# A change to a kernel

A Trainium2 kernel in Tile. Each change is traced through the code before it is run; then its result is given, and at the end why.

## The inputs

From the reference program:

~~~python
D_MODEL = 1024
BATCH = 1
SEQ = 512
DEPTH = 1
MIX_WIDTH = D_MODEL
GMLP_WIDTH = MIX_WIDTH // 2
RWKV_WIDTH = MIX_WIDTH - GMLP_WIDTH
HEAD_DIM = 64
GMLP_HEADS = GMLP_WIDTH // HEAD_DIM
RWKV_HEADS = RWKV_WIDTH // HEAD_DIM
CHUNK = 128
DECAY_LORA = 32
ICLR_LORA = 32
GATE_LORA = 96
RWKV_PROJ = 3 * RWKV_WIDTH + DECAY_LORA + ICLR_LORA + GATE_LORA
IN_WIDTH = 2 * GMLP_WIDTH + RWKV_PROJ
N_GROUPS = 4
EXPERTS_PER_GROUP = 8
N_EXPERTS = N_GROUPS * EXPERTS_PER_GROUP
TOP_K = 2
EXPERT_HIDDEN = 512
MOE_BLOCK = 128
RMS_EPS = 1e-6
LN_EPS = 1e-5
GN_EPS = 64e-5
DEPTH_2 = 2
PLE_DIM = 256
N_EVEN = (DEPTH_2 + 1) // 2
N_ODD = DEPTH_2 // 2
SSD_HEADS = 16
SSD_HEAD_DIM = 64
SSD_INNER = SSD_HEADS * SSD_HEAD_DIM
SSD_GROUPS = 2
SSD_HPG = SSD_HEADS // SSD_GROUPS
SSD_STATE = 128
SSD_CONV = 4
SSD_CHUNK = 128
SSD_XBC = SSD_INNER + 2 * SSD_GROUPS * SSD_STATE
SC_DIM = 1024
SC_CONV = 3
MIX_IN = SSD_INNER + SSD_XBC + SSD_HEADS + 3 * SC_DIM
MIX_OUT = SSD_INNER + SC_DIM
def setup_inputs(seed=0):
    out = dict(first_inputs(seed))
    for name, value in second_inputs(seed + 1).items():
        if name != "x":
            out[name + "_2"] = value
    return out
def setup_inputs(seed=0):
    import zlib
    import numpy as np
    out = dict(_drawn_inputs(seed))
    spreads = {}
    factors = {'ada_b': 4.974,
     'norm1_g': 3.462,
     'gmlp_ln_w': 7.621,
     'gmlp_ln_b': 29.05,
     'gmlp_bs': 3.46,
     'rwkv_w2': 6.962,
     'rwkv_a0': 2.727,
     'rwkv_k_k': 26.138,
     'rwkv_k_a': 5.449,
     'rwkv_gn_w': 27.071,
     'rwkv_gn_b': 46.335,
     'norm2_g': 3.524,
     'router_group_b': 8.0,
     'router_expert_b': 22.628,
     'ssd_conv_b_2': 8.0,
     'ssd_d_2': 4.399,
     'ssd_norm_w_2': 29.595,
     'b_qkv_2': 8.0,
     'attn_sinks_2': 8.0,
     'b_o_2': 5.052,
     'b_ple_gate_2': 8.0}
    for name, (base, spread) in spreads.items():
        noise = np.random.default_rng([zlib.crc32(name.encode()), seed]).standard_normal(out[name].shape)
        drawn = base * np.exp(spread * noise) if base else spread * noise
        out[name] = jnp.asarray(drawn.astype(out[name].dtype))
    for name, factor in factors.items():
        out[name] = (out[name] * factor).astype(out[name].dtype)
    return out
~~~

## The kernel

This version passes the check below. Parts that the changes do not touch are left out, as marked.

~~~python
import math
from contextlib import ExitStack
from itertools import zip_longest
import numpy as np
import concourse.bass as bass
import concourse.tile as tile
from concourse import mybir
F32 = mybir.dt.float32
F32R = mybir.dt.float32r
BF16 = mybir.dt.bfloat16
I32 = mybir.dt.int32
U32 = mybir.dt.uint32
AF = mybir.ActivationFunctionType
OP = mybir.AluOpType
AX = mybir.AxisListType
PSUM = bass.MemoryType.PSUM
T = 512
WT = 1024
D = 1024
DC = D // 128
# ... lines 21 to 45 left out
def k_split(n, kk=8):
    return [min(WT // n, kk - k) for k in range(0, kk, WT // n)]
def pack_cols(w, groups):
    out = []
    for g in groups:
        k = 0
        for kt in k_split(len(g), w.shape[0] // 128):
            out.append(w[k * 128:(k + kt) * 128][:, g].reshape(kt, 128, len(g)).transpose(1, 0, 2).reshape(128, -1))
# ... lines 54 to 56 left out
def _const_array(which):
    p = np.arange(128)[:, None]
    q = np.arange(128)[None, :]
    ph, q64 = p % 64, np.arange(64)[None, :]
    row = lambda v: np.broadcast_to(np.asarray(v, np.float32)[None, :], (128, len(v)))
    if which == "c0":
        parts = [("ident", (p == q)), ("ones", np.ones((128, 128))), ("su", (p <= q))]
    elif which == "c1":
        parts = [
            ("bd", (p // 64 == q // 64)),
            ("i64", (ph == q64)),
            ("mu64", (ph < q64)),
            ("mui64", (ph <= q64)),
        ]
        for s in (2, 4, 8, 16, 32):
            parts.append((f"lv{s}", (ph // (2 * s) == q64 // (2 * s)) & (ph % (2 * s) >= s) & (q64 % (2 * s) < s)))
        parts.append(("lv1", ph // 2 == q64 // 2))
        parts.append(("cstart", np.broadcast_to(np.arange(T)[None, :] % 64 != 0, (128, T))))
# ... lines 75 to 95 left out
def lay_out(inp):
# ... lines 97 to 132 left out
    f["rw"] = np.concatenate([a["router_group_w"][0], a["router_expert_w"][0]], axis=1)
# ... lines 134 to 139 left out
    f["rows2"] = np.concatenate([a["ssd_dt_bias_2"], a["ssd_a_log_2"], a["attn_sinks_2"], a["b_qkv_2"][:, 1280:]], axis=1)
# ... lines 141 to 144 left out
    f["pT"] = a["p_2"][:, 0].transpose(0, 2, 1)
# ... lines 146 to 148 left out
class Core:
    def __init__(self, tc, ctx, A):
        self.tc, self.nc, self.A, self.ctx = tc, tc.nc, A, ctx
        nc = self.nc
        pool = lambda **k: ctx.enter_context(tc.tile_pool(**k))
        self.cp = pool(name="cp", bufs=1)
        self.psx = None
        self.pvt = self.cp.tile([128, NPV], F32, name="pvt")
# ... lines 157 to 162 stand in the diff
    def c(self, n):
        w, o, m = CONST[n]
        return self.cst[w][:, o:o + m]
    def pv(self, n, i=None):
        o, m = PV[n]
        return self.pvt[:, o:o + m] if i is None else self.pvt[:, o + i:o + i + 1]
    def open_x(self):
        self.xs = ExitStack()
        self.xp = self.xs.enter_context(self.tc.tile_pool(name="xp", bufs=1, side="right", reuse_waits="tile"))
        self.x = self.xp.tile([128, DC, T], F32, name="x")
    def close_x(self):
        self.xs.close()
    def banks(self, **n):
        if self.psx:
            self.psx.close()
        self.psx = ExitStack()
# ... lines 179 to 193 stand in the diff
        return r, kt, n
    def conv(self, r, kt, n):
        nc = self.nc
        m = kt * n
        hi, lo = self.wtile(self.hip, F32R, "whi"), self.wtile(self.lop, F32R, "wlo")
        nc.scalar.activation(hi[:, :m], r[:, :m], AF.Copy)
        nc.vector.tensor_tensor(lo[:, :m], r[:, :m], hi[:, :m], op=OP.subtract)
        return [(hi[:, i * n:(i + 1) * n], lo[:, i * n:(i + 1) * n]) for i in range(kt)]
    def prep(self, src, kt, n):
        return self.conv(*self.load(src, kt, n))
    def prep_cols(self, w, c0, n, k0=0, kn=None):
        kn = kn or w.shape[0] // 128
        per = WT // n
        out = []
        k = k0
        while k < k0 + kn:
            kt = min(per, k0 + kn - k)
            out += self.prep(w[k * 128:(k + kt) * 128, c0:c0 + n].rearrange("(k p) n -> p k n", p=128), kt, n)
            k += kt
        return out
    def mm3(self, ps, w, xh, xl, start, stop):
        nc = self.nc
        h, l = w
        nc.tensor.matmul(ps, h, xh, start=start, stop=False)
        nc.tensor.matmul(ps, h, xl, start=False, stop=False)
        nc.tensor.matmul(ps, l, xh, start=False, stop=stop)
    def split(self, src, xh, xl):
        self.nc.scalar.activation(xh, src, AF.Copy)
        self.nc.vector.tensor_tensor(xl, src, xh, op=OP.subtract)
    def linear(self, ws, x, evac, k_outer=False):
        n = ws[0][0].shape[1]
        nm = n // 128
        K = len(ws)
        sl = lambda w, m: (w[0][:, m * 128:(m + 1) * 128], w[1][:, m * 128:(m + 1) * 128])
        if k_outer:
            ps = [self.mm() for _ in range(nm)]
            for k in range(K):
                for m in range(nm):
                    self.mm3(ps[m], sl(ws[k], m), *x[k], start=(k == 0), stop=(k == K - 1))
            for m in range(nm):
                evac(m, ps[m])
        else:
            for m in range(nm):
                ps = self.mm()
                for k in range(K):
                    self.mm3(ps, sl(ws[k], m), *x[k], start=(k == 0), stop=(k == K - 1))
                evac(m, ps)
    def rsqrt(self, v, r0, tmp=None):
# ... lines 242 to 246 left out
        else:
            nc.scalar.activation(tmp, r0, AF.Square)
# ... lines 249 to 251 left out
class Weave:
# ... lines 253 to 256 left out
    def add(self, name, gen, after=(), pace=None, lead=0.0):
        self.tasks.append(dict(name=name, gen=gen, after=set(after), ready=None, pace=pace, lead=lead))
    def beat(self, gen, start, period):
        self.beats.append([start, period, gen])
    def then(self, ops):
        at = self.now
        for op in ops.split():
# ... lines 264 to 296 left out
def rms(K, t, xs):
    nc, c = K.nc, K.c
    ss = K.aux()
    for k in range(DC):
        sq = t(k % 2)
        nc.scalar.activation(sq, xs[k], AF.Square)
        nc.tensor.matmul(ss, c("ones"), sq, start=(k == 0), stop=(k == DC - 1))
    v = t(2)
    nc.vector.tensor_scalar(v, ss, 1.0 / D, 1e-6, op0=OP.mult, op1=OP.add)
    return K.rsqrt(v, t(3), t(0))
def first(K, dbg):
# ... lines 308 to 314 stand in the diff
    rw = er.enter_context(tc.tile_pool(name="rw", bufs=1))
    rw2 = er.enter_context(tc.tile_pool(name="rw2", bufs=3))
    rt_ = ExitStack()
    rt = rt_.enter_context(tc.tile_pool(name="rt", bufs=2))
    t = lambda n: rt.tile([128, T], F32, name="s_" + n, bufs=2)
    pvt = K.pvt
    K.const("c1", rw)
    c, pv = K.c, K.pv
    xin = []
    for h in range(2):
        for i in range(4):
            k = 4 * h + i
            xt = act.tile([128, T], F32, name="xl")
            nc.sync.dma_start(xt, A["xT"][128 * k:128 * k + 128, :])
            xin.append(xt)
    mod = K.cp.tile([128, 48], F32, name="mod")
    def ada_half(f):
        acc = rw.tile([128, 512], F32, name="acc")
# ... lines 333 to 346 left out
        for i in range(4):
            nc.tensor.matmul(pm[:, i:i + 1], acc[:, i * 128:(i + 1) * 128], c("ones")[:, :1], start=True, stop=True)
        for i in range(4):
            nc.tensor.matmul(pm[:, 4 + i:5 + i], row[:1, i * 128:(i + 1) * 128], c("ones")[:1, :1],
# ... lines 351 to 354 left out
    def ada_steps(c0, n):
        acc = rw.tile([128, n], F32, name="acc")
# ... lines 357 to 363 left out
        ps = K.aux()
        m = n // 128
        for i in range(m):
            nc.tensor.matmul(ps[:, i:i + 1], acc[:, i * 128:(i + 1) * 128], c("ones")[:, :1], start=True, stop=True)
# ... lines 368 to 370 left out
    def modulate(f):
        G = K.cp.tile([128, 4], F32, name=f"nG{f}")
        nc.vector.scalar_tensor_tensor(G, mod[:, 8 + 4 * f:12 + 4 * f], 1.0, pv("norm1_g")[:, 4 * f:4 * f + 4],
                                       op0=OP.add, op1=OP.mult)
        for i in range(4):
# ... lines 376 to 382 left out
            h.append((xh, xl))
# ... lines 384 to 388 left out
    for g in WIN_GROUPS:
        off.append(off[-1] + len(g) * 8)
    def win_head(i):
        return K.prep(A["w_in"][:, i * WT:(i + 1) * WT].rearrange("p (k n) -> p k n", k=8), 8, 128)
    def win(g):
        n = len(WIN_GROUPS[g])
        ws, o = [], off[g]
        for kt in k_split(n):
            ws += K.prep(A["w_in"][:, o:o + kt * n].rearrange("p (k n) -> p k n", k=kt), kt, n)
            o += kt * n
        return ws
    def wout(m):
        if m < 8:
            o = m * WOUT_A * 128
            return K.prep(A["w_out_a"][:, o:o + WOUT_A * 128].rearrange("p (k n) -> p k n", k=WOUT_A), WOUT_A, 128)
        m -= 8
        return K.prep(A["w_out_b"][m * 128:(m + 1) * 128, None, :], 1, 1024)
# ... lines 406 to 409 left out
    def take():
        while todo and len(made) < AHEAD + 1:
            made.append(todo.pop(0)())
        return made.pop(0)
    omm = rw.tile([128, 14], F32, name="omm")
    o = PV["mu_l0"][0]
    nc.vector.tensor_scalar(omm, pvt[:, o:o + 14], -1.0, 1.0, op0=OP.mult, op1=OP.add)
    oka = rw.tile([128, 4], F32, name="oka")
    nc.vector.tensor_scalar(oka, pv("k_a"), -1.0, 1.0, op0=OP.mult, op1=OP.add)
    def shift(ps, out, name, i):
        col = PV[name][0] + i
        nc.scalar.activation(out, ps, AF.Copy, scale=omm[:, col - o:col - o + 1])
        nc.vector.scalar_tensor_tensor(out[:, 1:], ps[:, :T - 1], pvt[:, col:col + 1], out[:, 1:],
                                       op0=OP.mult, op1=OP.add)
    wa2 = rw.tile([64, 512], F32, name="wa2")
    nc.gpsimd.dma_start(wa2, A["wa2"])
    g2 = rw.tile([128, 512], F32, name="g2")
    nc.gpsimd.memset(g2[:32], 0.0)
    nc.gpsimd.dma_start(g2[32:], A["g2"])
    lx = rw.tile([128, T], F32, name="lx")
    lg = rw.tile([128, T], F32, name="lg")
    heads = [K.mm(), K.mm(), K.aux("inv"), K.aux("ix"), K.aux("it")]
    def head(ms, f, tiles):
        for i in range(4):
            for m in ms:
                w = tiles[m][i] if m < 4 else tiles[m][4 * f + i]
                K.mm3(heads[m], w, *h[4 * f + i], start=(f + i == 0), stop=(f + i == 4))
# ... lines 437 to 440 left out
    for ms in ((0, 1), (2, 3), (4,)):
        if 4 in ms:
            tv = take()
        for _ in head(ms, 0, [t0[:4], t0[4:], t1[:4], t1[4:], tv if 4 in ms else None]):
# ... lines 445 to 449 left out
    tiles = [t0[:4], t0[4:], t1[:4], t1[4:], tv]
# ... lines 451 to 454 left out
    shift(heads[1], lg, "mu_l1", 0)
    nc.scalar.activation(lg, lg, AF.Sigmoid)
    Z = {}
    yT = {}
# ... lines 459 to 461 left out
    for m in range(3):
        Z[0, m] = rt.tile([128, T], F32, name="z_" + "rkv"[m])
        shift(heads[2 + m], Z[0, m], ("mu_r", "mu_k", "mu_v")[m], 0)
    def lin_pair(j):
        for m in range(3):
            ws = take()
            ps = K.mm()
            for k in range(8):
                K.mm3(ps, ws[k], *h[k], start=(k == 0), stop=(k == 7))
                if k < 7:
                    yield (0.64, "", "a0.95 v1.13") if k == 0 else (0.64, "")
            o = rt.tile([128, T], F32, name="z_" + "rkv"[m])
# ... lines 474 to 477 left out
    HS = (slice(0, 64), slice(64, 128))
    CC = [slice(i * 64, (i + 1) * 64) for i in range(8)]
    mb = lambda n, w=8: c(n)[:, None, :].to_broadcast([128, w, 64])
    ST = {}
    def prod(l, r, same=False, bank="aux"):
        ps = K.aux(bank)
# ... lines 484 to 488 left out
        ps = K.aux()
# ... lines 490 to 494 left out
    def rwkv_a(j):
        r, k, v = Z[j, 0], Z[j, 1], Z[j, 2]
        js = slice(j * 128, (j + 1) * 128)
        ps = K.aux()
        nc.tensor.matmul(ps, wa2[:32, js], lx[:32], start=True, stop=True)
        sg = t("sg")
        nc.scalar.activation(sg, ps, AF.Sigmoid, bias=pv("w0", j))
        yield 0.43, "", "a1.85"
        ps = K.aux()
        nc.tensor.matmul(ps, wa2[32:64, js], lx[32:64], start=True, stop=True)
        a = t("a")
        nc.scalar.activation(a, ps, AF.Sigmoid, bias=pv("a0", j))
        kk = t("kk")
        nc.vector.tensor_scalar(kk, k, pv("k_k", j), None, op0=OP.mult)
        sq = t("kt")
        nc.scalar.activation(sq, kk, AF.Square)
# ... lines 511 to 518 left out
        ps = K.aux()
        nc.tensor.matmul(ps, c("bd"), sq, start=True, stop=True)
        nc.vector.tensor_scalar(sq, ps, 1e-24, None, op0=OP.max)
        yield 0.85, "v0.6 v0.6 v0.1 v0.6 v0.6"
        bt = t("bt")
        ri = K.rsqrt(sq, t("e1"), bt)
        e1 = t("cs")
        nc.scalar.activation(e1, dm, AF.Exp, scale=-E05)
        nc.scalar.activation(dm, dm, AF.Exp, scale=E05)
        nc.scalar.activation(sg, sg, AF.Exp, scale=-E05)
        nc.scalar.activation(fc[:, :7], fc[:, :7], AF.Exp, scale=-E05)
# ... lines 530 to 539 left out
        nt = rw.tile([128, T], F32, name="s_nt", bufs=2)
        arb = keep("arb")
        def within(src, oa, orr):
            for hf in range(2):
# ... lines 544 to 550 left out
                fs = slice(hf * 4, hf * 4 + 4)
                nc.vector.tensor_tensor(c8(oa)[:, fs, :], pq[:, :, 0, :], mb("mu64", 4), op=OP.mult)
                nc.vector.tensor_tensor(c8(orr)[:, fs, :], pq[:, :, 1, :], mb("mui64", 4), op=OP.mult)
# ... lines 554 to 556 left out
        nc.scalar.activation(a, a, AF.Identity, scale=pv("k_a", j), bias=oka[:, j:j + 1])
# ... lines 558 to 570 left out
        ps = K.aux()
        nc.tensor.matmul(ps, c("bd"), k2, start=True, stop=True)
        bon = keep("bon")
        nc.vector.tensor_tensor(bon, ps, v, op=OP.mult)
# ... lines 575 to 578 left out
        U, y1 = keep("U"), rw2.tile([128, T], F32, name="q_y1", bufs=4)
# ... lines 580 to 586 left out
    def rwkv_inv(j):
        nt = ST[j]["nt"]
        X, XT = rw.tile([128, T], F32, name="s_X"), keep("XT")
        nc.vector.tensor_tensor(c8(XT), c8(nt), mb("lv1"), op=OP.mult)
        nc.vector.tensor_tensor(c8(XT), c8(XT), mb("i64"), op=OP.add)
        ps = prod(nt, c("i64"), same=True, bank="inv")
# ... lines 593 to 595 left out
        for sz in (2, 4, 8, 16, 32):
            P = rw.tile([128, T], F32, name="s_P")
# ... lines 598 to 634 left out
    def rwkv_out(j):
        q = ST[j]
        art, S, U, arb = q["art"], q["S"], q["U"], q["arb"]
        js = slice(j * 128, (j + 1) * 128)
        py = K.aux()
# ... lines 640 to 648 left out
        nc.vector.tensor_tensor(y, py, y, op=OP.add)
        ps = K.aux()
# ... lines 651 to 653 left out
        sq = rw.tile([128, T], F32, name="o_sq")
        nc.scalar.activation(sq, y, AF.Square)
        ps = K.aux()
        nc.tensor.matmul(ps, c("bd"), sq, start=True, stop=True)
        nc.vector.tensor_scalar(sq, ps, 1.0 / 64, 64e-5, op0=OP.mult, op1=OP.add)
        ri = K.rsqrt(sq, rw.tile([128, T], F32, name="o_ri"))
# ... lines 660 to 663 left out
        ps = K.aux()
        nc.tensor.matmul(ps, g2[:, js], lg, start=True, stop=True)
        nc.vector.tensor_tensor(y, y, ps, op=OP.mult)
    vn = []
    def gmlp_v(q):
        wv = take()
        for b in range(4):
            ps = K.mm()
            bs = slice(b * 128, (b + 1) * 128)
            for k in range(8):
                xh, xl = h[k]
                wh, wl = wv[k]
                nc.tensor.matmul(ps[:, :256], xh[:, bs], wh, start=(k == 0), stop=False)
                nc.tensor.matmul(ps[:, :256], xl[:, bs], wh, start=False, stop=False)
                nc.tensor.matmul(ps[:, :256], xh[:, bs], wl, start=False, stop=(k == 7))
                if k % 2:
                    yield 0.64, ""
            if q == 0:
                vn.append(rw.tile([128, 512], F32, name="vn", bufs=4))
# ... lines 683 to 695 left out
    def gmlp_u():
# ... lines 697 to 714 left out
        for m in range(4):
            ws = take()
            ps = K.mm()
            for k in range(8):
                K.mm3(ps, ws[k], *h[k], start=(k == 0), stop=(k == 7))
# ... lines 720 to 733 left out
            gm.append(g)
# ... lines 735 to 737 left out
    def fin(i, y):
        xh = act.tile([128, T], F32R, name="xh")
        xl = act.tile([128, T], F32R, name="xl")
        K.split(y, xh, xl)
        yT[i] = (xh, xl)
    def add_x(m, ps):
        nc.vector.scalar_tensor_tensor(K.x[:, m, :], ps, mod[:, 16 + m:17 + m], K.x[:, m, :], op0=OP.mult, op1=OP.add)
    def out_a():
        for m in range(8):
            ws = take()
            ps = K.mm()
            for k in range(WOUT_A):
                K.mm3(ps, ws[k], *yT[k], start=(k == 0), stop=(k == WOUT_A - 1))
                yield (0.64, "", "a0.95 v1.13") if k == 0 else (0.64, "")
            add_x(m, ps)
    w = Weave(tc)
    w.done.add("L0")
    for n in DENSE:
        after = [DENSE[i - 1] for i in [DENSE.index(n)] if i] + dict(L2=["A0"], L3=["A1"], u=["A3"]).get(n, [])
# ... lines 757 to 766 left out
    rt_.close()
    tl = er.enter_context(tc.tile_pool(name="tl", bufs=1))
    K.xts = ExitStack()
    K.xt = K.xts.enter_context(tc.tile_pool(name="xt", bufs=1, side="right")).tile([128, 4, D], F32, name="xt")
    K.open_x()
    for k in range(DC):
# ... lines 773 to 781 left out
    wb = [take()[0], take()[0]]
    K.banks(mm=4, aux=4)
    gs = tl.tile([128, 2, DC], F32, name="gs")
    nc.vector.scalar_tensor_tensor(gs[:, 0], mod[:, 32:40], 1.0, pv("norm2_g"), op0=OP.add, op1=OP.mult)
    nc.vector.tensor_copy(gs[:, 1], mod[:, 24:32])
    rwt, rbt = tl.tile([128, DC, 36], F32, name="rwt"), tl.tile([128, 36], F32, name="rbt")
    nc.gpsimd.dma_start(rwt, A["rw"].rearrange("(k p) n -> p k n", p=128))
    nc.gpsimd.dma_start(rbt[:1], A["rb"].rearrange("n o -> o n"))
    rwg = tl.tile([128, DC, 36], F32, name="rwg")
    nc.vector.tensor_tensor(rwg, rwt, gs[:, 0, :, None].to_broadcast([128, DC, 36]), op=OP.mult)
    zero = tl.tile([128, 148], F32, name="zero")
    nc.gpsimd.memset(zero, 0.0)
    ps = K.aux()
    for k in range(DC):
        nc.tensor.matmul(ps[:, :36], gs[:, 1, k:k + 1].to_broadcast([128, 128]), rwt[:, k, :], start=(k == 0), stop=False)
    nc.tensor.matmul(ps[:, :36], c("ones")[:1], rbt[:1], start=False, stop=True)
    K.lc = K.cp.tile([128, 36], F32, name="lc")
    nc.vector.tensor_copy(K.lc, ps[:, :36])
    ps = K.aux()
    nc.tensor.transpose(ps[:16, :128], gs.rearrange("p i k -> p (i k)"), c("ident"))
    gt = tl.tile([16, 128], F32, name="gt")
    nc.vector.tensor_copy(gt, ps[:16, :128])
    gd = tc.dram_tile([2, D], F32, name="gd")
    nc.gpsimd.dma_start(gd.rearrange("i (k p) -> (i k) p", k=DC), gt)
# ... lines 806 to 813 stand in the diff
            bs = slice(b * 128, (b + 1) * 128)
            nc.tensor.transpose(pt[:, bs], xm[:, bs], c("ident"))
        for b in range(4):
# ... lines 817 to 837 stand in the diff
    if dbg:
        dbg(K, locals())
    es.close()
DENSE = ["L1", "v0", "L2", "v1", "L3", "u"]
# ... lines 842 to 847 stand in the diff
def moe(K, dbg):
# ... lines 849 to 860 stand in the diff
    h2d = tc.dram_tile([T, D], F32, name="h2d")
    yd = tc.dram_tile([T, D], F32, name="yd")
    one16, bef16 = mo.tile([128, 128], BF16, name="one16"), mo.tile([128, 128], BF16, name="bef16")
    nc.scalar.activation(one16, c("ones"), AF.Copy)
    nc.scalar.activation(bef16, c("before"), AF.Copy)
    gate0 = A["moe_gate"][0].rearrange("(p k) n -> p k n", p=128)
    def weights(name, e):
        src = A["moe_" + name][e]
        if len(src.shape) == 3:
            src = src.rearrange("o k n -> (o k) n")
        src = src.rearrange("(p k) n -> p k n", p=128)
        kt = WT // src.shape[2]
        hs = []
        for k in range(0, src.shape[1], kt):
            hs += K.prep(src[:, k:k + kt, :], kt, src.shape[2])
        return hs
    raw0 = [K.load(gate0[:, k:k + 2, :], 2, 512) for k in range(0, 8, 2)]
# ... lines 878 to 884 stand in the diff
        nc.vector.scalar_tensor_tensor(L[:, b, :], K.lg[:, b * 36:(b + 1) * 36], r[:, b:b + 1], K.lc,
                                       op0=OP.mult, op1=OP.add)
    for b in range(4):
        bs = slice(b * 128, (b + 1) * 128)
        ht = rt.tile([128, D], F32, name="ht", bufs=2)
        nc.scalar.activation(ht, K.xt[:, b, :], AF.Copy, scale=r[:, b:b + 1])
        nc.sync.dma_start(h2d[bs, :], ht)
        nc.sync.dma_start(yd[bs, :], K.xt[:, b, :])
    n = [0]
    def sm(shape, dt=F32, p=None):
        n[0] += 1
        return (p or rt).tile([128] + shape, dt, name=f"r{n[0]}")
# ... lines 897 to 938 left out
    nc.tensor.matmul(ps_r[:, :128], bef16, Es.rearrange("p b e -> p (b e)"), start=True, stop=False,
                     skip_group_check=True)
    for b in range(4):
        nc.tensor.matmul(rk3[:, b + 1:5, :], one16, Es[:, b:b + 1, :].to_broadcast([128, 4 - b, 32]), start=False,
                         stop=(b == 3), skip_group_check=True)
    ps_c = ps_r[:, 128:160]
    cnt, st, zero32 = sm([32], p=mo), sm([32], p=mo), sm([32])
# ... lines 946 to 949 left out
    sti = sm([32], I32, p=mo)
# ... lines 951 to 964 left out
    for i in range(2):
# ... lines 966 to 968 left out
        for b in range(4):
            R = rt.tile([128, 128], F32, name="R", bufs=3)
# ... lines 971 to 974 left out
    rank = sm([2, 4], p=mo)
    V.tensor_tensor(tmp, E2, both(rk3[:, :4, :]), op=OP.mult)
    V.tensor_reduce(rank, tmp, axis=AX.X, op=OP.add)
    yrow = sm([2, 4], p=mo)
    V.tensor_scalar(yrow[:, 0, :], c("tok"), 1.0, None, op0=OP.add)
    V.tensor_scalar(yrow[:, 1, :], c("tok"), 1.0, None, op0=OP.add)
    wtk = sm([2, 4], p=mo)
    V.tensor_copy(wtk, wt)
    ps_y = K.aux()
    for i in range(2):
        for b in range(4):
            R = rt.tile([128, 128], F32, name="R", bufs=3)
            V.tensor_scalar(R[:, :BLK], c("io128")[:, :BLK], rank[:, i, b:b + 1], None, op0=OP.is_equal)
            B = rt.tile([128, 64], F32, name="B2", bufs=3)
# ... lines 989 to 993 left out
        f, yi, w, ps = f[:BLK], yi[:BLK], w[:BLK], ps[:BLK]
# ... lines 995 to 999 left out
    yi, ws = rows_of(ps_y, 32, lambda _, sh, dt=F32: sm(sh, dt, p=mo))
    for r in raw0:
        wg0 += K.conv(*r)
    grow = mo.tile([128, D], F32, name="grow")
    for q in range(2):
        ps = K.aux()
        for i in range(4):
            dg = rt.tile([128, 128], F32, name="dg", bufs=2)
            V.tensor_scalar(dg, c("ident"), mod[:, 40 + 4 * q + i:41 + 4 * q + i], None, op0=OP.mult)
            nc.tensor.matmul(ps[:, i * 128:(i + 1) * 128], c("ones"), dg, start=True, stop=True)
        nc.scalar.activation(grow[:, q * 512:(q + 1) * 512], ps, AF.Copy)
    V.memset(xsort[:, :, SLOTS:], 0.0)
    x0 = [mo.tile([128, DC, BLK], F32R, name=n_) for n_ in ("x0h", "x0l")]
    for s in range(8):
        xg = rt.tile([128, D], F32, name="xg", bufs=4)
# ... lines 1015 to 1017 left out
        for q in range(2):
            ps = K.aux()
            for i in range(4):
                nc.tensor.transpose(ps[:, i * 128:(i + 1) * 128], xv[:, 4 * q + i, :], c("ident"))
            for i in range(4):
                k = 4 * q + i
                o, p_ = xsort[:, k, s * 128:(s + 1) * 128], ps[:, i * 128:(i + 1) * 128]
                if q:
                    nc.scalar.activation(o, p_, AF.Identity, bias=K.gs[:, 1, k:k + 1], scale=K.gs[:, 0, k:k + 1])
                else:
                    V.tensor_scalar(o, p_, K.gs[:, 0, k:k + 1], K.gs[:, 1, k:k + 1], op0=OP.mult, op1=OP.add)
        if s == 0:
            K.split(xsort[:, :, :BLK], *x0)
    K.ple = tc.dram_tile([2, D, T], F32, name="ple")
    for i in range(2):
        p = rt.tile([128, 2, T], F32, name="p")
        nc.sync.dma_start(p, A["pT"][i].rearrange("(k p) t -> p k t", p=128))
        ph, pl = rt.tile([128, 2, T], F32R, name="ph"), rt.tile([128, 2, T], F32R, name="pl")
        K.split(p, ph, pl)
        wp = [K.prep(A["w_ple"][i][k * 128:(k + 1) * 128, None, :], 1, D)[0] for k in range(2)]
        for m in range(8):
            ms = slice(m * 128, m * 128 + 128)
            ps = K.mm()
            for k in range(2):
                K.mm3(ps, (wp[k][0][:, ms], wp[k][1][:, ms]), ph[:, k, :], pl[:, k, :], start=(k == 0), stop=(k == 1))
            o = rt.tile([128, T], F32, name="po", bufs=2)
            nc.scalar.activation(o, ps, AF.Copy)
            nc.sync.dma_start(K.ple[i, ms, :], o)
    nx, qe, qs = sm([32], p=mo), sm([32], p=mo), sm([32], p=mo)
    V.tensor_scalar(nx, cnt, BLK + 0.5, None, op0=OP.is_gt)
    for lim in range(2 * BLK, T, BLK):
        V.scalar_tensor_tensor(nx, cnt, lim + 0.5, nx, op0=OP.is_gt, op1=OP.add)
    V.tensor_tensor_scan(qe, nx, zero32, 0.0, op0=OP.add, op1=OP.add)
    V.tensor_tensor(qs, qe, nx, op=OP.subtract)
    nxi = sm([1], I32, p=mo)
    V.tensor_copy(nxi, qe[:, 31:32])
    E32 = [sm([4, 32], p=mo) for _ in range(2)]
    for i in range(2):
        nc.gpsimd.tensor_copy(E32[i], E[i])
    E = E32
    er.close()
    K.xts.close()
    wk = pool(name="wk", bufs=2)
    def lin(ps, xh, xl, ww, n0=0):
# ... lines 1062 to 1067 left out
    def gated(e, start, wg=None):
        if start is None:
            xh, xl = x0
        else:
            xh = wk.tile([128, DC, BLK], F32R, name="exh")
            xl = wk.tile([128, DC, BLK], F32R, name="exl")
            K.split(xsort[:, :, bass.ds(start, BLK)], xh, xl)
        pg, pu = K.mm()[:BLK], K.mm()[:BLK]
        lin(pg, xh, xl, wg or weights("gate", e))
        g = wk.tile([BLK, 512], F32, name="eg")
        nc.scalar.activation(g, pg, AF.Silu)
        lin(pu, xh, xl, weights("up", e))
        V.tensor_tensor(g, g, pu, op=OP.mult)
        return g
    def turned(g):
# ... lines 1083 to 1088 left out
        K.split(pt[:, :4 * BLK].rearrange("p (k t) -> p k t", k=4), hh, hl)
        return hh, hl
    def down(e, hh, hl, yi, w):
        wd = weights("down", e)
        y = wk.tile([BLK, D], F32, name="ey")
        for q in range(2):
            pd = K.aux()[:BLK]
            lin(pd, hh, hl, wd, q * 512)
            qs_ = slice(q * 512, (q + 1) * 512)
# ... lines 1098 to 1100 left out
    def overflow(total):
        eo = ExitStack()
        ov = eo.enter_context(tc.tile_pool(name="ov", bufs=1))
# ... lines 1104 to 1121 left out
        qt, pl_ = om("qt", [2, 4]), om("pl", [2, 4])
# ... lines 1123 to 1134 left out
        ps = K.aux()
# ... lines 1136 to 1155 left out
        eo.close()
    hid = None
    for e in range(32):
        start = None
        if e:
            start = nc.values_load(sti[0:1, e:e + 1], engines=(ET.Activation, ET.DVE), min_val=0, max_val=SLOTS,
                                   skip_runtime_bounds_check_because="the starts are sums of the experts' counts")
        g = gated(e, start, None if e else wg0)
        if e:
            down(e - 1, *hid, yi[:, e - 1:e], ws[:, e - 1:e])
        hid = turned(g)
    down(31, *hid, yi[:, 31:], ws[:, 31:])
    total = nc.values_load(nxi[0:1, 0:1], min_val=0, max_val=MORE,
                           skip_runtime_bounds_check_because="no more blocks lie beyond the experts' first")
    with tc.If(total > 0):
# ... lines 1171 to 1176 stand in the diff
        self.K, self.t = K, t
        self.s, self.q = t("s"), t("q")
        self.n = [0, 0]
    def add(self, x, half=None):
        nc = self.K.nc
        sl = slice(0, T) if half is None else HALVES[half]
        hs = (0, 1) if half is None else (half,)
        if self.n[hs[0]] == 0:
            nc.scalar.activation(self.s[:, sl], x[:, sl], AF.Copy)
            nc.scalar.activation(self.q[:, sl], x[:, sl], AF.Square)
        else:
            sq = self.t("sq")
            nc.scalar.activation(sq[:, sl], x[:, sl], AF.Square)
            nc.vector.tensor_tensor(self.s[:, sl], self.s[:, sl], x[:, sl], op=OP.add)
            nc.vector.tensor_tensor(self.q[:, sl], self.q[:, sl], sq[:, sl], op=OP.add)
        for h in hs:
            self.n[h] += 1
    def finish(self, half):
        K, nc = self.K, self.K.nc
        sl = HALVES[half]
        p1, p2 = K.aux(), K.aux()
        nc.tensor.matmul(p1[:, sl], K.c("ones"), self.s[:, sl], start=True, stop=True)
        nc.tensor.matmul(p2[:, sl], K.c("ones"), self.q[:, sl], start=True, stop=True)
        m, v = self.s[:, sl], self.q[:, sl]
        nc.scalar.activation(m, p1[:, sl], AF.Copy, scale=1.0 / D)
        sq = self.t("sq")[:, sl]
        nc.scalar.activation(sq, p1[:, sl], AF.Square, scale=1.0 / D)
        nc.vector.scalar_tensor_tensor(v, p2[:, sl], 1.0 / D, sq, op0=OP.mult, op1=OP.subtract)
        nc.vector.tensor_scalar(v, v, 0.0, 1e-5, op0=OP.max, op1=OP.add)
        self.m, self.r = m, K.rsqrt(v, self.t("r")[:, sl], sq)
    def apply(self, x, half, g, b, xh, xl):
        nc = self.K.nc
        sl = HALVES[half]
        x, xh, xl = x[:, sl], xh[:, sl], xl[:, sl]
        nc.vector.tensor_tensor(x, x, self.m, op=OP.subtract)
        nc.vector.tensor_tensor(x, x, self.r, op=OP.mult)
        nc.vector.tensor_scalar(x, x, g, b, op0=OP.mult, op1=OP.add)
        self.K.split(x, xh, xl)
def second(K, out, dbg=None):
    tc, nc, A = K.tc, K.nc, K.A
    c, pv, V = K.c, K.pv, nc.vector
    es = ExitStack()
    K.weights(es, 4, 7, 7)
    rows = K.mid.tile([128, 304], F32, name="rows2")
    r_ = A["rows2"]
    nc.gpsimd.dma_start(rows, bass.AP(tensor=r_.tensor, offset=r_.offset, ap=[[0, 128], [1, 304]]))
    dtb, alog, snk, bv = rows[:, 0:16], rows[:, 16:32], rows[:, 32:48], rows[:, 48:304]
    act = es.enter_context(tc.tile_pool(name="act", bufs=4, reuse_waits="tile"))
    spare = []
    def four():
        return tuple(act.tile([128, 4, T], F32R, name=n_) for n_ in ("xh", "xl"))
    def pair():
        if not spare:
            h_, l_ = four()
            spare.extend((h_[:, i_], l_[:, i_]) for i_ in range(4))
        return spare.pop(0)
    eb = ExitStack()
    fp = eb.enter_context(tc.tile_pool(name="fn", bufs=1, reuse_waits="tile"))
    x = fp.tile([128, DC, T], F32, name="x0")
# ... lines 1236 to 1240 left out
    ys = [fp.tile([128, D], F32, name=f"y{b}") for b in range(4)]
# ... lines 1242 to 1246 left out
    bc_ps = [K.mm() for _ in bcw]
    def normed(b):
        bs = slice(b * 128, (b + 1) * 128)
        sq = fp.tile([128, D], BF16, name="sq")
        v, r = (fp.tile([128, 1], F32, name=n_, bufs=2) for n_ in ("nv", "nr"))
        nc.scalar.activation(sq, ys[b], AF.Square, accum_out=v)
        V.tensor_scalar(v, v, 1.0 / D, 1e-6, op0=OP.mult, op1=OP.add)
        K.rsqrt(v, r)
        V.tensor_scalar(ys[b], ys[b], r, None, op0=OP.mult)
        for q in range(2):
            qs = slice(4 * q, 4 * q + 4)
# ... lines 1258 to 1261 left out
            V.tensor_tensor(x[:, qs, bs], ps.rearrange("p (k t) -> p k t", k=4),
                            pv("final_g")[:, qs, None].to_broadcast([128, 4, 128]), op=OP.mult)
            K.split(x[:, qs, bs], x4[q][0][:, :, bs], x4[q][1][:, :, bs])
    def bc(half, k):
        hs = HALVES[half]
        for p, w in zip(bc_ps, bcw):
            K.mm3(p[:, hs], w[k], x3[k][0][:, hs], x3[k][1][:, hs], start=(k == 0), stop=(k == DC - 1))
    for half in range(2):
        for b in range(2):
            normed(2 * half + b)
        for k in range(DC):
            bc(half, k)
    xd = tc.dram_tile([D, T], F32, name="xd")
    for k in range(DC):
        nc.scalar.dma_start(xd[k * 128:(k + 1) * 128, :], x[:, k, :])
    eb.close()
    eb = ExitStack()
    sp = eb.enter_context(tc.tile_pool(name="ssd", bufs=1, reuse_waits="tile"))
    sp2 = eb.enter_context(tc.tile_pool(name="ssd2", bufs=2, reuse_waits="tile"))
# ... lines 1281 to 1283 left out
    def ev_conv(m):
        def ev(i, ps):
# ... lines 1286 to 1288 left out
            nc.scalar.activation(tmp, ps, AF.Identity, scale=pv("conv3", j), bias=pv("conv_b", j))
# ... lines 1290 to 1300 left out
    for j, ps in enumerate(bc_ps):
# ... lines 1302 to 1305 left out
    K.split(wdr, wdh, wdl)
    ps = K.mm()
    for k in range(DC):
        ks = slice(k * 16, k * 16 + 16)
        K.mm3(ps[:16], (wdh[:, ks], wdl[:, ks]), *x3[k], start=(k == 0), stop=(k == DC - 1))
    dtT = t1("ar")
    nc.scalar.activation(dtT[:16], ps[:16], AF.Copy)
    ps = K.mm()
# ... lines 1314 to 1321 left out
    nc.scalar.activation(y, y, AF.Exp, scale=-1.0)
# ... lines 1323 to 1338 left out
    ps = K.aux()
# ... lines 1340 to 1342 left out
    ps = K.aux()
    nc.tensor.matmul(ps[:, :64], c("ones"), fl(da), start=True, stop=True)
# ... lines 1345 to 1349 left out
    ps = K.aux()
# ... lines 1351 to 1358 left out
    def short(i0):
        wb, wc, wh = (group(2560 + o + i0 * 128) for o in (0, 1024, 2048))
        for i in range(2):
# ... lines 1362 to 1370 left out
            nc.scalar.activation(o, a, AF.Copy, scale=pv("sc2", j))
            for d in (1, 2):
                V.scalar_tensor_tensor(o[:, d:], a[:, :T - d], pv(f"sc{2 - d}", j), o[:, d:], op0=OP.mult, op1=OP.add)
            K.linear(cut(wb), x3, lambda m, ps: pp.update(b=ps))
            V.tensor_tensor(o, pp["b"], o, op=OP.mult)
            xh, xl = pair()
            K.split(o, xh, xl)
            ysc.append((xh, xl))
    state = {}
    def ssd(b, g):
        bs = slice(b * 128, (b + 1) * 128)
        hs = slice(g * 8, g * 8 + 8)
        px = K.aux()
        for i in range(4):
            nc.tensor.transpose(px[:, i * 128:(i + 1) * 128], xf[4 * g + i][:, bs], c("ident"))
# ... lines 1386 to 1389 left out
        ps = K.aux()
        nc.tensor.matmul(ps[:, :128], Bf[g][:, bs], Cf[g][:, bs], start=True, stop=True)
# ... lines 1392 to 1402 left out
        if b:
            nc.scalar.activation(row, row, AF.Exp)
            V.tensor_tensor(row, row, Cf[g][:, None, bs].to_broadcast([128, 8, 128]), op=OP.mult)
        py = K.aux()
# ... lines 1407 to 1411 left out
        if b < 3:
# ... lines 1413 to 1415 left out
            nc.tensor.transpose(ps[:, :128], Bf[g][:, bs], c("ident"))
# ... lines 1417 to 1426 left out
        for i in range(4):
            m = 4 * g + i
            V.scalar_tensor_tensor(xf[m][:, bs], xf[m][:, bs], pv("dskip", m), py[:, i * 128:(i + 1) * 128],
# ... lines 1430 to 1435 left out
    for g in range(2):
        acc = {}
        def ev(i, ps, m0):
# ... lines 1439 to 1442 left out
            sq = t2("cv")
            nc.scalar.activation(sq, xf[m], AF.Square)
            if "a" not in acc:
                acc["a"] = t1("v")
                V.tensor_copy(acc["a"], sq)
            else:
                V.tensor_tensor(acc["a"], acc["a"], sq, op=OP.add)
# ... lines 1450 to 1452 left out
        ps = K.aux()
        nc.tensor.matmul(ps, c("ones"), acc["a"], start=True, stop=True)
# ... lines 1455 to 1457 left out
        for m in range(4 * g, 4 * g + 4):
            V.scalar_tensor_tensor(xf[m], xf[m], pv("ssd_g", m), r, op0=OP.mult, op1=OP.mult)
            ysd[m] = pair()
            K.split(xf[m], *ysd[m])
    eb.close()
    K.open_x()
    for k in range(DC):
        nc.scalar.dma_start(K.x[:, k, :], xd[k * 128:(k + 1) * 128, :])
    lp = es.enter_context(tc.tile_pool(name="lp", bufs=1, reuse_waits="tile"))
    lp2 = es.enter_context(tc.tile_pool(name="lp2", bufs=2, reuse_waits="tile"))
    lt = lambda n: lp.tile([128, T], F32, name="l_" + n)
    lt2 = lambda n: lp2.tile([128, T], F32, name="l2_" + n)
    def residual(ws, ys, m0, ln=None, scale=ALPHA, bias=None, k_outer=False):
        K.linear(ws, ys, lambda i, ps: add_to(m0 + i, ps, None, ln, scale, bias), k_outer)
    def add_to(m, ps, half, ln, scale, bias):
        sl = slice(0, T) if half is None else HALVES[half]
        x, ps = K.x[:, m, sl], ps[:, sl]
# ... lines 1475 to 1483 left out
    def residual_norm(wss, ys, m0, ln, g, b, i, scale=ALPHA, bias=None):
# ... lines 1485 to 1498 left out
        ps = [K.mm() for _ in ws]
# ... lines 1500 to 1504 left out
    def ffn_ple(i, xs, last):
# ... lines 1506 to 1537 left out
        new = []
        gate = lambda cg: K.prep_cols(A["w_ple_gate"][i], cg * 256, 256)
        def ev(m, ps):
            pl = lt2("h")
# ... lines 1542 to 1552 left out
        for m, ps in enumerate(linear_halves([cols(w, j) for w in (gate(0), gate(1)) for j in range(2)], xs)):
# ... lines 1554 to 1564 left out
    ap = eq.enter_context(tc.tile_pool(name="at", bufs=1, reuse_waits="tile"))
    ap2 = eq.enter_context(tc.tile_pool(name="at2", bufs=2, reuse_waits="tile"))
    K.const("c3", ap)
    K.banks(mm=2, sc=2, pt=2, po=2)
# ... lines 1569 to 1574 left out
    for b in range(4):
        ps = K.mm()
        bs = slice(b * 128, (b + 1) * 128)
# ... lines 1578 to 1585 left out
    def attend(kc, b):
        bs = slice(b * 128, (b + 1) * 128)
# ... lines 1588 to 1590 left out
        po = K.aux("po")
        for s in range(2):
            hs = slice(s * 64, s * 64 + 64)
            for i0 in (0, 2):
# ... lines 1595 to 1601 left out
                for i in range(2):
                    V.tensor_tensor_reduce(out=P[:, i, :n], in0=ps[:, i * 256:i * 256 + n], in1=band[:, 256 - n:],
                                           scale=0.125, scalar=snk[:, h0 + i:h0 + i + 1], op0=OP.add, op1=OP.max,
                                           accum_out=m[:, i:i + 1])
# ... lines 1606 to 1609 left out
                for i in range(2):
                    nc.scalar.activation(P[:, i, :n], P[:, i, :n], AF.Exp, bias=nm[:, i:i + 1],
                                         accum_out=sm_[:, i:i + 1])
# ... lines 1613 to 1652 left out
    K.banks(mm=4, aux=4)
# ... lines 1654 to 1662 left out
        K = Core(tc, ctx, A)
# ... lines 1664 to 1670 left out
    arrays, A = {}, {}
    for name, a in lay_out(inputs).items():
        arrays[f"in_{name}_dram"] = a
        A[name] = nc.dram_tensor(f"in_{name}_dram", a.shape, mybir.dt.from_np(a.dtype), kind="ExternalInput").ap()
# ... lines 1675 to 1679 left out
~~~

## The check

Each version is built for the chip and then run in the instruction-level simulator with its race detector on. The run must end, and the outputs must be finite and agree with the reference within bounds. A version can fail by a data race, a semaphore race, a deadlock, NaN or inf, wrong values, a read of memory that it has not written, or a refusal by the build. The simulator fills memory that was never written with NaN and refuses most reads of bytes that still belong to an earlier tile. Tile gives a tile its slot at its first write; tiles of one tag take their slots in the order in which the code first writes them, while other ready work may be reordered; a deadlock over slots is found when the kernel is built.

## Change 1, to the kernel above

~~~diff
--- before.py
+++ after.py
@@ -157,6 +157,8 @@
         nc.sync.dma_start(self.pvt, A["pv"])
         self.cst = {}
         self.const("c0", self.cp)
+        self.mid = pool(name="mid", bufs=1)
+        self.we = ctx.enter_context(ExitStack())
     def const(self, n, pool):
         self.cst[n] = pool.tile([128, CONSTS[n].shape[1]], F32, name="cst_" + n)
         self.nc.sync.dma_start(self.cst[n], self.A[n])
@@ -179,15 +181,19 @@
         self.ctx.push(self.psx)
         self.psp = {k: self.psx.enter_context(self.tc.tile_pool(name="ps_" + k, bufs=v, space=PSUM))
                     for k, v in n.items()}
-    def weights(self, es, raw, hi, lo):
-        self.raw, self.hip, self.lop = ([es.enter_context(self.tc.tile_pool(name=n, bufs=b, reuse_waits="tile"))]
-                                        for n, b in (("raw", raw), ("hip", hi), ("lop", lo)))
+    def weights(self, es, raw, hi, lo, more=False):
+        new = [[es.enter_context(self.tc.tile_pool(name=n, bufs=b, reuse_waits="tile"))] * b
+               for n, b in (("raw", raw), ("hip", hi), ("lop", lo))]
+        if more:
+            new = [a + b for a, b in zip((self.raw, self.hip, self.lop), new)]
+        self.raw, self.hip, self.lop = new
     def mm(self):
         return self.psp["mm"].tile([128, T], F32, name="mm")
     def aux(self, tag="aux"):
         return self.psp[tag].tile([128, T], F32, name=tag)
     def wtile(self, pools, dt, name):
-        return pools[0].tile([128, WT], dt, name=name)
+        pools.append(pools.pop(0))
+        return pools[-1].tile([128, WT], dt, name=name)
     def load(self, src, kt, n):
         r = self.wtile(self.raw, F32, "raw")
         self.nc.sync.dma_start(r[:, :kt * n].rearrange("p (k n) -> p k n", k=kt), src)
@@ -308,7 +314,7 @@
     tc, nc, A = K.tc, K.nc, K.A
     K.banks(mm=2, aux=2, inv=1, ix=1, it=1, seq=1)
     es = ExitStack()
-    K.weights(es, 3, 3, 3)
+    K.weights(K.we, 3, 3, 3)
     pool = lambda **k: es.enter_context(tc.tile_pool(**k))
     act = pool(name="act", bufs=8)
     er = ExitStack()
@@ -806,8 +812,8 @@
     K.gs = K.cp.tile([128, 2, DC], F32, name="gsp")
     nc.gpsimd.dma_start(K.gs, gd.rearrange("i (p k) -> p i k", k=DC))
     K.lg = K.aux()
-    nc.tensor.matmul(K.lg[:, :148], c("ones")[:1], zero[:1], start=True, stop=False, skip_group_check=True)
-    def turn(m, sq):
+    nc.tensor.matmul(K.lg[:, :144], c("ones")[:1], zero[:1, :144], start=True, stop=False, skip_group_check=True)
+    def turn(m):
         pt = K.aux()
         xm, last = K.x[:, m, :], m == DC - 1
         for b in range(4):
@@ -817,21 +823,28 @@
             bs = slice(b * 128, (b + 1) * 128)
             nc.tensor.matmul(K.lg[:, b * 36:(b + 1) * 36], xm[:, bs], rwg[:, m, :], start=False, stop=last,
                              skip_group_check=True)
-            nc.tensor.matmul(K.lg[:, 144 + b:145 + b], sq[:, bs], c("ones")[:, :1], start=False, stop=last,
-                             skip_group_check=True)
         nc.scalar.activation(K.xt[:, :, m * 128:(m + 1) * 128], pt.rearrange("p (b f) -> p b f", b=4), AF.Copy)
-    sqs = []
-    for m in range(DC):
-        ps = K.mm()
-        ms = slice(m * 128, m * 128 + 128)
-        for i in range(2):
-            K.mm3(ps, (wb[i][0][:, ms], wb[i][1][:, ms]), *yT[6 + i], start=(i == 0), stop=(i == 1))
-        add_x(m, ps)
+    cuts = (0, 5, 8)
+    K.sq = K.cp.tile([128, 2, 4], F32, name="sq2")
+    for m in range(DC + 1):
+        if m < DC:
+            ps = K.mm()
+            ms = slice(m * 128, m * 128 + 128)
+            for i in range(2):
+                K.mm3(ps, (wb[i][0][:, ms], wb[i][1][:, ms]), *yT[6 + i], start=(i == 0), stop=(i == 1))
+            add_x(m, ps)
         if m > 0:
-            turn(m - 1, sqs.pop())
-        sqs.append(rw.tile([128, T], F32, name="o_sq" if m % 2 else "o_ri"))
-        nc.scalar.activation(sqs[-1], K.x[:, m, :], AF.Square)
-    turn(DC - 1, sqs.pop())
+            turn(m - 1)
+        if m in cuts[1:]:
+            i = cuts.index(m)
+            for b in range(4):
+                fs = K.xt[:, b, cuts[i - 1] * 128:m * 128]
+                sq = tl.tile([128, 640], BF16, name="sq")[:, :(m - cuts[i - 1]) * 128]
+                if i == 1 or b % 2:
+                    nc.scalar.activation(sq, fs, AF.Square, accum_out=K.sq[:, i - 1, b:b + 1])
+                else:
+                    nc.vector.tensor_tensor_reduce(out=sq, in0=fs, in1=fs, scale=1.0, scalar=0.0, op0=OP.mult,
+                                                   op1=OP.add, accum_out=K.sq[:, i - 1, b:b + 1])
     K.mod = mod
     K.close_x()
     er.close()
@@ -842,6 +855,7 @@
 LEAD = dict(A=0.0, I=0.0, Q=15.5, O=16.8)
 PACE = dict(L1=1.6, v0=0.91, L2=1.52, v1=3.16, L3=2.5, u=1.35, out=1.98)
 BIG = 1.0e6
+RAW2 = 3
 SLOTS = 2 * T
 BLK = 96
 MORE = 10
@@ -849,12 +863,10 @@
     tc, nc, A = K.tc, K.nc, K.A
     c, pv, mod = K.c, K.pv, K.mod
     ET = mybir.EngineType
-    K.mid = K.ctx.enter_context(tc.tile_pool(name="mid", bufs=1))
     es = ExitStack()
-    K.weights(es, 6, 7, 7)
     pool = lambda **k: es.enter_context(tc.tile_pool(reuse_waits="tile", **k))
     mo = pool(name="mo", bufs=1)
-    mo2 = pool(name="mo2", bufs=2)
+    K.weights(es, RAW2, 4, 4, True)
     xsort = mo.tile([128, DC, SLOTS + BLK], F32, name="xsort")
     K.const("c2", mo)
     wg0 = []
@@ -878,7 +890,8 @@
     er = ExitStack()
     rt = er.enter_context(tc.tile_pool(name="rt", bufs=1, reuse_waits="tile"))
     v, r = rt.tile([128, 4], F32, name="n0"), rt.tile([128, 4], F32, name="n1")
-    nc.vector.tensor_scalar(v, K.lg[:, 144:148], 1.0 / D, 1e-6, op0=OP.mult, op1=OP.add)
+    nc.vector.tensor_tensor(v, K.sq[:, 0], K.sq[:, 1], op=OP.add)
+    nc.vector.tensor_scalar(v, v, 1.0 / D, 1e-6, op0=OP.mult, op1=OP.add)
     K.rsqrt(v, r)
     L = rt.tile([128, 4, 36], F32, name="L")
     for b in range(4):
@@ -1171,6 +1184,7 @@
         overflow(total)
     K.yd = yd
     es.close()
+    K.we.close()
 HALVES = (slice(0, T // 2), slice(T // 2, T))
 class LayerNorm:
     def __init__(self, K, t):
~~~

### Trace

1. The hunks in order.
- `Core.__init__`: pool `mid` and stack `K.we` are opened right after `cp`.
- `weights`: each list holds its pool repeated `b` times; `more=True` appends new lists to the old. `wtile` rotates the list and allocates from the entry just moved.
- `first`: the raw, hip and lop pools (3 each) go on `K.we`, so they outlive `first`.
- `K.lg`: the zeroing matmul covers 144 columns; `turn(m)` loses its square matmuls.
- Tail loop: `range(DC + 1)`, cuts (0, 5, 8), sums of squares into `K.sq` [128,2,4], scratch `sq` in `tl`.
- `moe`: `mid` and `mo2` go; weights become 3/4/4 with `more=True`; `v` comes from `K.sq`.
- End of `moe`: `K.we.close()`.

2. Is the nesting of pools sound? The left side holds cp, mid, then raw/hip/lop of `K.we`, then `act` and the rest of `first`. `es.close()` in `first` removes what lies above `K.we`. `moe` opens `mo` and the new weight pools, closes `es`, then `K.we`. That is last in, first out. `second` calls `K.weights(es, 4, 7, 7)` without `more`, so the lists are replaced and no closed pool is used. `mid` now exists earlier under the same name; `rows2` still finds it.

3. Space in `moe`: old weights 6+7+7 = 20 tiles of 4 KiB; new ones 9 on `K.we` plus 11, again 20. No growth there. Whether an unseen line uses `mo2` cannot be told.

4. Does the tail loop cover every feature once? At m=0: `ps`, `add_x(0)`, no turn. At m=5: `turn(4)` has written xt columns 512:640, then i=1 squares 0:640, all four b on ScalarE. At m=8 the first branch is skipped, `turn(7)` writes 896:1024, and i=2 squares 640:1024, width 384, b=0,2 on VectorE and b=1,3 on ScalarE. All eight `K.sq` columns are written before `moe` reads them, and `K.sq[:, 0] + K.sq[:, 1]` is the full sum per token, in the partition-by-b layout that columns 144:148 had.

5. Are the operands legal? The ScalarE form (BF16 output, fp32 `accum_out`) is the one in `normed`. `tensor_tensor_reduce` appears in `attend` with the same arguments; here both inputs are the same SBUF slice, so they start in the same quadrant, and `accum_out` is fp32. The BF16 elementwise output is only scratch. Whether the builder objects to it is not shown; nothing printed says so.

6. `K.lg`: the opening matmul clears the bank's bits and sets those of columns 0:144. The router matmuls write b*36 up to 144 and accumulate onto zeros. No reader of 144:148 is left in the printed lines. That closes on `nc.vector.tensor_tensor(v, K.sq[:, 0], K.sq[:, 1], op=OP.add)`.

7. Now the rotation in `moe`. Let P be the old hip pool (3 slots) and Q the new one (4 slots). The hip list is [P,P,P,Q,Q,Q,Q]; in `first` all entries were P, and the sum rebuilds the list fresh. `wtile` thus hands out P,P,P,Q,Q,Q,Q,P,... The lop list does the same.

8. Who takes tiles, in code order? `raw0` loads take only raw tiles: P,P,P,Q of their own list, with 3 slots each. Then `for r in raw0: wg0 += K.conv(*r)` takes four hi tiles: tiles 0,1,2 in P and tile 3 in Q. Next the `K.ple` loop takes two per trip through `K.prep(A["w_ple"]...)`: i=0 takes tiles 4,5 (Q,Q); i=1 takes tile 6 (Q) and tile 7, which wraps to P.

9. Is a P slot free for tile 7? P has three slots, holding wg0's tiles 0,1,2. Their readers are the matmuls `lin(pg, xh, xl, wg or weights("gate", e))` of `gated(0, None, wg0)`, written after the whole ple loop. A free Q slot (tiles 4 and 5 are released after i=0) does not help, because `pools[-1].tile` has fixed the pool. The old single pool of 7 slots held 4 for wg0 and left 3 for all four ple tiles in turn, so it had no such shortage.

10. Could the scheduler run gate matmuls of expert 0 early and free P? They write `pg = K.mm()`, tag `mm`. Tiles of one tag are first written in code order, and ple trip i=1 has eight `ps = K.mm()` before `pg`. Their k=0 matmuls can start with tile 6, but each `ps` also needs `wp[1]`, tile 7, before its evacuation. With `K.banks(mm=4, aux=4)`, four `ps` tiles fill the slots half-accumulated, and the fifth has none. Even if an unseen call had regrouped the banks, there are 8 PSUM banks, `aux` takes some, and eight `ps` tiles must precede `pg`. So `pg` never gets its first write.

11. The cycle: tile 7 (hi) waits for a wg0 tile in P; that waits for `pg`'s matmuls; `pg` waits for the ple `ps` tiles; those wait for tile 7. The lo tiles close the same cycle. Could an earlier prep in unseen router lines shift the rotation? The printed lines between `K.weights(..., True)` and the convs have none, and `wg0` is filled only there.

12. Remaining places. In the expert loop, tiles are used up in order, a few at a time, so the split pools would behave much like a ring. `K.we.close()` after `es.close()` adds no new access.

13. Weighing: the sums of squares, `K.lg` and pool nesting hold. The two-pool rotation produces a slot cycle on every schedule allowed by tag order, and it is met when slots are assigned during the build. The residual doubt is over unseen lines shifting the rotation or a builder refusal earlier. The forecast is a deadlock over slots.

Verdict before the run: it deadlocks (chance of passing: 10 in 100).

### Result

The version deadlocked.

~~~text
DeadlockException: Deadlock detected!
Tile whi_5187 (needed by I-5189, InstActivation from kernel.py::205) is waiting for a slot of tag 'whi' (without tag= or offset=, a tile's tag is its name) of pool 'hip' (bufs=3); all of that tag's slots are held by whi_4848, whi_4852, whi_4856.
Tile raw_5394 (needed by I-5395, InstDMACopy from kernel.py::199) is waiting for a slot of tag 'raw' (without tag= or offset=, a tile's tag is its name) of pool 'raw' (bufs=3); all of that tag's slots are held by raw_5185, raw_5320, raw_5388.
Tile whi_5390 (needed by I-5392, InstActivation from kernel.py::205) is waiting for a slot of tag 'whi' (without tag= or offset=, a tile's tag is its name) of pool 'hip' (bufs=4); all of that tag's slots are held by whi_4860, whi_5181, whi_5334, whi_5340.
Tile mm_5231 (needed by I-5232, InstMatmult from kernel.py::223) is waiting for a slot of tag 'mm' (without tag= or offset=, a tile's tag is its name) of pool 'ps_mm' (bufs=4); all of that tag's slots are held by mm_5191, mm_5201, mm_5211, mm_5221.
Tile raw_5444 (needed by I-5445, InstDMACopy from kernel.py::199) is waiting for a slot of tag 'raw' (without tag= or offset=, a tile's tag is its name) of pool 'raw' (bufs=3); all of that tag's slots are held by raw_5326, raw_5406, raw_5438.
If the tiles on a line above must be live at the same time, raise bufs= for their tag or give some of them another tag.
  line 1690, in kernel: with tile.TileContext(nc) as tc:
~~~

## Trying a fix

Steps 7 to 11 found it: whi_5187 is tile 7, pool hip with bufs=3 holds wg0's whi_4848, whi_4852, whi_4856, and mm_5231 is the fifth ple tile. Converting raw0 between the ple trips moves the long-lived tiles so that tile 7 meets released slots.

~~~diff
--- before.py
+++ after.py
@@ -1012,6 +1012,4 @@
         return yi, w
     yi, ws = rows_of(ps_y, 32, lambda _, sh, dt=F32: sm(sh, dt, p=mo))
-    for r in raw0:
-        wg0 += K.conv(*r)
     grow = mo.tile([128, D], F32, name="grow")
     for q in range(2):
@@ -1044,4 +1042,7 @@
     K.ple = tc.dram_tile([2, D, T], F32, name="ple")
     for i in range(2):
+        if i:
+            for r in raw0:
+                wg0 += K.conv(*r)
         p = rt.tile([128, 2, T], F32, name="p")
         nc.sync.dma_start(p, A["pT"][i].rearrange("(k p) t -> p k t", p=128))
~~~

Ple trip 0 takes tiles 0 and 1 from the old pool, wg0 takes 2 there and 3 to 5 in the new one, and trip 1 takes 6 in the new pool and 7 in a released old slot. Raw tiles 4 and 5 fit beside raw0, while 6 and 7 follow its conversion. Later groups hold four consecutive tiles. No space is added. The main doubt is left-out code in overflow or a numeric fault that the deadlock hid. Chance of passing: 85 in 100.

The patched version passed the check.

The run confirms that the patched version builds and passes; it was not run on a chip. It cures the fault and keeps the change. It gives up converting `raw0` before ple trip 0, so its raw tiles stay held longer. Correction: "mm_5231 is the fifth ple tile" holds only within trip `i=1`, since trip 0 took eight. Running ple after expert 0's gate could perhaps also serve, with its `rt` tiles moved, since `er.close()` comes first.

## Why change 1 failed

The deciding rule is that tiles of one tag get their first writes in code order, as the check states, and that `pools[-1].tile` binds a tile to one pool by its place in that order. A free slot in the other pool cannot serve it. The same order of first writes keeps `pg` of expert 0 behind the `ps` tiles of trip `i=1`, so the readers that would release wg0's slots cannot run first. Before the change the ple loop stood in the same place, protected by one hip pool of 7.

On a chip. The build stops while the instructions are being ordered, so no program exists and nothing reaches a chip.

The trace in hindsight. Step 9 decided it, and the counts of steps 8 and 10 hold.

Step 5 is false in "`tensor_tensor_reduce` appears in `attend` with the same arguments": there it is `scale=0.125`, `scalar=snk[...]`, `OP.add`, `OP.max`; here 1.0, 0.0, `OP.mult`, `OP.add`.

The message lists no `wlo` tile, but step 11's claim about the lo tiles follows from the code: the lop list rotates in the same way and wg0 holds the same slots there. The write of that lo tile also reads the hi tile that never gets its slot.

Step 11 could not see whether left-out router lines shift the rotation; the tile numbers in the message agree with no shift. Step 5's builder doubt is settled: the patched version keeps the `tensor_tensor_reduce` lines and passed. Step 3's doubt about `mo2` is settled too, since that version builds without the pool. No second fault was named, and none showed.

To carry over. When one ring of buffers is split into several pools chosen by rotation, number the tiles in code order and check that no tile wraps into a pool whose slots are all held for consumers that cannot run until that tile has been used. A consumer written later is in that position when, as here, its PSUM tile queues in one tag behind the PSUM tiles of that tile's own users, and these fill all of the tag's slots while they wait for that tile.
